# A change to a kernel

A Trainium2 kernel in raw Bass. Each change is traced through the code before it is run; then its result is given, and at the end why.

## The inputs

From the reference program:

~~~python
D_MODEL = 1024
BATCH = 1
SEQ = 512
DEPTH = 2
N_A = DEPTH // 2
N_B = DEPTH - N_A
POOL_WINDOWS = (2, 4, 8, 16)
POOL_GROUP = D_MODEL // len(POOL_WINDOWS)
N_HEADS = 16
HEAD_DIM = 64
N_KV_GROUPS = 4
HEADS_PER_GROUP = N_HEADS // N_KV_GROUPS
CMP_STRIDE = 16
CMP_LEN = 2 * CMP_STRIDE
CMP_HIDDEN = 128
SLC_BLOCK = 64
N_SELECT = 16
WINDOW = 512
Q_BLOCK = 64
N_BRANCH = 3
ROPE_THETA = 500000.0
ROT_DIM = HEAD_DIM // 4
D_FF = 2816
CONV_W = 3
PLE_DIM = 256
EPS = 1e-6
NEG = -1e30
FORCE_SCORE = 1e4
N_Q_HEADS = 8
N_KV_HEADS = 2
GROUP = N_Q_HEADS // N_KV_HEADS
WINDOW_2 = 128
ATTN_BLOCK = WINDOW_2
Q_WIDTH = N_Q_HEADS * HEAD_DIM
KV_WIDTH = N_KV_HEADS * HEAD_DIM
NUM_BUCKETS = 32
MAX_DISTANCE = 128
CONV_CHANNELS = D_MODEL // 2
CONV_WIDTH = 31
EVEN_IN = Q_WIDTH + 2 * KV_WIDTH + 2 * CONV_CHANNELS
EVEN_CAT = Q_WIDTH + CONV_CHANNELS
LRU_WIDTH = D_MODEL
LRU_HEADS = 8
LRU_BLOCK = LRU_WIDTH // LRU_HEADS
LRU_CONV_WIDTH = 4
RG_LRU_C = 8.0
RMS_EPS = 1e-6
LN_EPS = 1e-5
def setup_inputs(seed=0):
    out = dict(first_inputs(seed))
    for name, value in second_inputs(seed + 1).items():
        if name != "x":
            out[name + "_2"] = value
    return out
def setup_inputs(seed=0):
    import zlib
    import numpy as np
    out = dict(_drawn_inputs(seed))
    spreads = {}
    factors = {'norm_kv': 4.431,
     'cmp_pos_k': 8.0,
     'ffn_conv_b': 2.669,
     'norm_ple': 5.079,
     'norm_ffn1_2': 4.685,
     'norm_mix_2': 3.375,
     'norm_ffn2_2': 5.568,
     'attn_sinks_2': 27.675,
     'conv_ln_g_2': 22.066,
     'conv_ln_b_2': 22.727,
     'gate_a_b_2': 47.764,
     'gate_x_b_2': 31.503,
     'norm_final_2': 22.041,
     'conv_b_b_2': 8.0,
     'lru_conv_b_2': 4.387,
     'rel_bias_2': 3.17}
    for name, (base, spread) in spreads.items():
        noise = np.random.default_rng([zlib.crc32(name.encode()), seed]).standard_normal(out[name].shape)
        drawn = base * np.exp(spread * noise) if base else spread * noise
        out[name] = jnp.asarray(drawn.astype(out[name].dtype))
    for name, factor in factors.items():
        out[name] = (out[name] * factor).astype(out[name].dtype)
    return out
~~~

## The kernel

This version passes the check below. Parts that the changes do not touch are left out, as marked.

~~~python
from contextlib import ExitStack
import concourse.bass as bass
import numpy as np
from concourse import mybir
F32 = mybir.dt.float32
F32R = mybir.dt.float32r
BF16 = mybir.dt.bfloat16
I32 = mybir.dt.int32
ALU = mybir.AluOpType
ACT = mybir.ActivationFunctionType
AX = mybir.AxisListType.X
P = 128
T = 512
NT = T // P
D = 1024
ND = D // P
DFF = 2816
NF = DFF // P
HALF_F = NF // 2
SLOT = 16
# ... lines 21 to 24 left out
QK_SCALE = HD ** -0.5
# ... lines 26 to 31 left out
TAPS = 31
PAD = 3
CC = 4
BLOCK_F = 383
MAGIC = 12582912.0
TWO_PI = float(2 * np.pi)
PI32 = 3.1415925
C1 = 6.28125
C2 = float(np.float32(np.floor((TWO_PI - C1) * 2 ** 20) / 2 ** 20))
C3 = float(np.float32(TWO_PI - C1 - C2))
# ... lines 42 to 73 left out
PREPS = ["up0", "ple0", "kv", "up1", "ple1", "final1", "up2", "mixe", "up3", "up4", "mixo", "up5", "final2"]
GAIN = {"up0": "ffn0", "ple0": "ple0", "kv": "kv", "up1": "ffn1", "ple1": "ple1", "up2": "ffn2", "mixe": "mixe",
        "up3": "ffn3", "up4": "ffn4", "mixo": "mixo", "up5": "ffn5"}
PREP_OF = {n: i for i, n in enumerate(PREPS)}
H_COUNT = {}
_at = 0
for _name in PREPS:
    H_COUNT[_name] = _at
# ... lines 82 to 89 left out
STAGE_ORDER = []
# ... lines 91 to 97 left out
NEXT_PREP = {"pool": "up0", "down0": "ple0", "ple0": "kv", "wout0": "up1", "down1": "ple1", "ple1": "final1",
             "final1": "up2", "down2": "mixe", "wout1": "up3", "down3": "up4", "down4": "mixo", "wout2": "up5",
             "down5": "final2"}
BAND = P + CS
# ... lines 102 to 104 left out
ROPE_FREE = [FREE0["kproj"] + 5 + _r for _r in range(4)] + [None] + [FREE0["qproj"] + 1 + _r for _r in range(8)]
# ... lines 106 to 109 left out
T_ORDER = (0, 2, 3, 1)
USES = ((0,), (1,), (2, 3))
SLOTS = 4
CS_BANKS = (2, 3, 4, 7)
FLIP_BANKS = (1, 2, 7, 3)
ACC_BANKS = {1: 5, 2: 6}
Q_BANKS = (0, 1, 6)
# ... lines 117 to 123 stand in the diff
for _t in range(TAPS - 1 - FIRST_TAPS):
    TAP_STEPS += [(1, FIRST_TAPS + _t), (2, _t)]
TAP_STEPS += [(2, _t) for _t in range(TAPS - 1 - FIRST_TAPS, TAPS - 1)]
TAP_STEPS += [(CC - 1, _t) for _t in range(PE_TAPS, TAPS)]
TAP_PLACE = {_s: _i for _i, _s in enumerate(TAP_STEPS)}
IN_BANK = sum(EIN_TAPS.values()) + 6
MOVED_AT = {_c: 1 + max(_i for _i, _s in enumerate(TAP_STEPS[:IN_BANK]) if _s[0] == _c) for _c in (1, 2)}
# ... lines 131 to 140 left out
def pairs(eng, n, body, peel=0):
    if n > 2:
        for i in range(peel):
            body(i)
        with eng.Fori(peel, n - 1) as i:
            body(i)
        body(n - 1)
    else:
        for i in range(n):
            body(i)
def build(nc, a, stop_after=None):
    with ExitStack() as ctx:
        def sb(name, shape, dt=F32, to=ctx):
            return to.enter_context(nc.sbuf_tensor(name, shape, dt))
        def sem(name):
            return ctx.enter_context(nc.semaphore(name))
# ... lines 157 to 161 left out
        with ExitStack() as part:
            eprobs = [sb(f"eprobs{i}", [P, NT, 2 * P], to=part) for i in range(3)]
            eturned = [sb(f"eturned{i}", [P, 7 * P], to=part) for i in range(3)]
        h_hi = sb("h_hi", [P, ND, T], F32R)
# ... lines 166 to 170 left out
        rs = sb("rs", [P, T])
# ... lines 172 to 175 left out
        sq = sb("sq", [P, T])
        silu_g = sb("silu_g", [P, T])
# ... lines 178 to 180 left out
        eps = sb("eps", [P, 2])
# ... lines 182 to 199 left out
        with ExitStack() as part:
# ... lines 201 to 228 left out
            with ExitStack() as sub:
                rcos = sb("rcos", [P, T], to=sub)
                rsin = sb("rsin", [P, T], to=sub)
            o_f = [sb(f"o_f{i}", [P, T], to=part) for i in range(2)]
        with ExitStack() as part:
            beyond_act = sb("beyond_act", [P, 2 * NF * T], to=part)
            g_hi = sb("g_hi", [P, EARLY, T], F32R, to=part)
            g_lo = sb("g_lo", [P, EARLY, T], F32R, to=part)
            rs_one = sb("rs_one", [P, T], to=part)
            eps_ones = sb("eps_ones", [P, P], to=part)
# ... lines 239 to 244 stand in the diff
                relb = sb("relb", [32, 8], to=sub)
                onehot = sb("onehot", [32, BLOCK_F + 1], to=sub)
                outside = sb("outside", [8, BLOCK_F + 1], to=sub)
                diag = sb("diag", [8, BLOCK_F + 1], to=sub)
                flip = sb("flip", [P, P], to=sub)
# ... lines 250 to 254 left out
            glu = sb("glu", [P, CC, TAPS - 1 + T], to=part)
            cy = sb("cy", [P, CC, T], to=part)
# ... lines 257 to 272 left out
        bank = [ctx.enter_context(nc.psum_tensor(f"bank{i}", [P, T], F32)) for i in range(8)]
        STAT, CONV_A, CONV_G, MISC, LN = 4, 5, 6, 7, 7
# ... lines 275 to 284 left out
        h_hi_done, h_lo_done = sem("h_hi_done"), sem("h_lo_done")
        sq_done, sq_added = sem("sq_done"), sem("sq_added")
        stat_done, root_done, rs_done = sem("stat_done"), sem("root_done"), sem("rs_done")
        seeded, tapped, silu_done, hid_done = sem("seeded"), sem("tapped"), sem("silu_done"), sem("hid_done")
        act_hi_done, act_lo_done = sem("act_hi_done"), sem("act_lo_done")
# ... lines 290 to 298 left out
        h2_hi_done, h2_lo_done = sem("h2_hi_done"), sem("h2_lo_done")
# ... lines 300 to 314 left out
        qk_done, max_done, nmax_done, exp_done = sem("qk_done"), sem("max_done"), sem("nmax_done"), sem("exp_done")
        fac_done, turned = sem("fac_done"), sem("turned")
        kept_a, pv_done = sem("kept_a"), sem("pv_done")
        o_hi_done, o_lo_done = sem("o_hi_done"), sem("o_lo_done")
        e_loaded, diag_mm, diag_vec, diag_out, diag_in, flipped, bias_kept = (
# ... lines 320 to 326 stand in the diff
        ln_mm, ln_vec, ln_sq, ln_act, ln_hi, ln_lo = (
            sem(n) for n in ("ln_mm", "ln_vec", "ln_sq", "ln_act", "ln_hi", "ln_lo"))
# ... lines 329 to 333 left out
        gel_done, y_done, y_hi, y_lo, e_norm, glu_zero = (sem(n) for n in ("gel_done", "y_done", "y_hi", "y_lo", "e_norm", "glu_zero"))
        out_ready, stored = sem("out_ready"), sem("stored")
        fold_set, sq_sum_two = sem("fold_set"), hid[:, 1]
        def input_of(n, k):
            return (g_hi[:, k], g_lo[:, k]) if n == 2 and k < EARLY else (h_hi[:, k], h_lo[:, k])
# ... lines 339 to 344 stand in the diff
            return vec[:, at:at + 1] if isinstance(at, int) else vec[:, bass.ds(at, 1)]
        enabled = STAGE_ORDER if stop_after is None else STAGE_ORDER[:STAGE_ORDER.index(stop_after) + 1]
        n_jobs = max([J0[s] + JOBS_OF[s] for s in enabled if s in J0])
# ... lines 348 to 351 left out
        def _(sp):
# ... lines 353 to 381 left out
            def load_all(stage):
                n = JOBS_OF[stage]
                if n < 8 or stage == "ple0":
                    for q in range(n):
                        load(stage, q, q)
                        if (stage, q) == ("kproj", 1):
# ... lines 388 to 394 stand in the diff
            for stage in enabled:
                if stage == "pool":
# ... lines 397 to 402 left out
                if stage in ("down0", "down1"):
                    l = int(stage[-1])
                    sp.wait_ge(hid_done, NF * (l + 1))
# ... lines 406 to 429 left out
        def _(pe):
# ... lines 431 to 458 left out
            def stats_of_both(stage):
                pe.wait_ge(fold_set, 2)
                pe.wait_ge(sq_added, 9 * (PREP_OF[stage] + 1))
# ... lines 462 to 464 left out
            def up(n):
                stage = f"up{n}"
                def body(i):
                    for u in range(2):
                        f, slot = 2 * i + u, (J0[stage] + u) % 2
                        pe.wait_ge(w_lo_done, J0[stage] + f + 1)
                        for g in range(2):
                            pe.wait_ge(acc_free, FREE0[stage] + 2 * f + g - 3)
                            for k in range(ND):
                                if u == 0 and g == 0:
                                    pe.wait_ge(h_lo_done, H_COUNT[stage] + k + 1)
# ... lines 476 to 482 stand in the diff
                stage, nxt = f"down{n}", NEXT_PREP[f"down{n}"]
                pe.wait_ge(acc_free, FREE0[stage] - 2)
                def body(i):
                    for u in range(4):
                        m, half, slot = 2 * i + u // 2, u % 2, (J0[stage] + u) % 2
# ... lines 488 to 500 stand in the diff
                def body(i):
                    for u in range(2):
# ... lines 503 to 505 left out
                        for k in range(ND):
                            if u == 0:
                                pe.wait_ge(h_lo_done, H_COUNT[stage] + k + 1)
                            mm = three(bank[2 * u][:], *tile_of(slot, k), h_hi[:, k], h_lo[:, k], k == 0, k == ND - 1)
                        mm.then_inc(seg_done, 1)
                        if isinstance(i, int) and m == 0:
# ... lines 512 to 660 left out
            def attention():
# ... lines 662 to 669 left out
                def qk(u, i):
                    s, b, g = unit(u)
                    t = T_ORDER[i]
                    n, cols = (t + 1) * P, slice(t * P, (t + 1) * P)
                    if u == 0 and i == 0:
                        pe.wait_ge(k_done, 8)
                        pe.wait_ge(k_hi_done, 16)
                        pe.wait_ge(k_lo_done, 8)
                        pe.wait_ge(acc_free, FREE0["qproj"] + 8)
                    if b == 0 and i == 0 and s < 12:
                        pe.wait_ge(q_lo_done, s + 1)
                    if b == 0 and i == 0 and s >= 12:
                        pe.wait_ge(cos_mul, 13 + s - 11)
                    if u >= 1:
                        pe.wait_ge(u_exp, 4 * (u - 1) + i + 1)
                    elif i == 1:
                        pe.wait_ge(cs_vec, CS_SHIFTED)
                    out = bank[t][:, 0:n]
                    pe.matmul(out, oq[:, s, cols], kst[:, b, g, 0, 0:n], start=True, stop=False)
                    pe.matmul(out, oq[:, s, cols], kst[:, b, g, 1, 0:n], start=False, stop=False)
                    pe.matmul(bank[t][:, cols], mask_bf[:, 0], mask_bf[:, 1], start=False, stop=True).then_inc(u_qk, 1)
                def turn(u, x):
                    n = 3 * u + x
                    if x == 0:
                        pe.wait_ge(u_scaled, NT * (u + 1))
                    if n >= 2:
                        pe.wait_ge(u_lo, n - 1)
                    else:
                        pe.wait_ge(cs_lo, n + 1)
                    for kb in USES[x]:
                        for t in range(kb, NT):
                            at, to = t * (t + 1) // 2 * P + kb * P, use_at(x, kb) + (t - kb) * P
                            mm = pe.transpose(bank[4 + n % 2][:, to:to + P], probs[u % 3][:, at:at + P], ident[:])
                    mm.then_inc(u_turned, 1)
                def pv(u, x):
                    s, b, g = unit(u)
                    n, out = 3 * u + x, bank[6 + s % 2]
                    if b == 0 and x == 0 and s >= 2:
                        pe.wait_ge(o_sum, s - 1)
                    if n == 0:
                        pe.wait_ge(acc_free, FREE0["vproj"] + NT)
                        pe.wait_ge(cs_lo, NT)
                    pe.wait_ge(u_lo, n + 1)
                    for kb in USES[x]:
                        at = n % SLOTS * T + use_at(x, kb)
                        wide = slice(at, at + (NT - kb) * P)
                        pe.matmul(out[:, kb * P:T], vst[:, kb, b, g], p_hi_ring[:, wide], start=b == 0 and kb == 0, stop=False)
                        mm = pe.matmul(out[:, kb * P:T], vst[:, kb, b, g], p_lo_ring[:, wide], start=False, stop=False)
                    mm.then_inc(u_pv, 1)
# ... lines 719 to 725 left out
                for u in range(UNITS + 4):
                    now, back, last = u < UNITS, 2 <= u < UNITS + 2, 3 <= u < UNITS + 3
# ... lines 728 to 751 left out
            def even():
# ... lines 753 to 780 left out
                def qk(u, t):
                    r, half = u // 2, u % 2
                    lo, n = (0, P) if t == 0 else ((t - 1) * P, 2 * P)
                    cols = slice(2 * P - n, 2 * P)
                    if u == 0 and t == 0:
# ... lines 786 to 794 stand in the diff
                def turn(u, x):
                    if x == 0:
                        pe.wait_ge(e_norm, 4 * (u + 1))
                    if u >= 1:
                        pe.wait_ge(kept_a, 2 * (u - 1) + x + 1)
                    elif x == 0:
                        pe.wait_ge(v_kept, 2)
                    else:
                        pe.wait_ge(y_tap, MOVED_AT[1])
                    for kb in (2 * x, 2 * x + 1):
                        for t in range(kb, min(kb + 2, NT)):
                            to, at = (kb % 2 * 2 + t - kb) * P, P if t == kb else 0
                            mm = pe.transpose(bank[4 + x][:, to:to + P], eprobs[u % 3][:, t, at:at + P], ident[:])
                    mm.then_inc(turned, 1)
                def pv(u, x):
                    r, half = u // 2, u % 2
                    if half == 0 and x == 0:
                        if r:
                            pe.wait_ge(o_lo_done, ND + r)
                        else:
                            pe.wait_ge(y_tap, MOVED_AT[2])
                    pe.wait_ge(kept_a, 2 * u + x + 1)
                    for kb in (2 * x, 2 * x + 1):
                        n, at = min(2, NT - kb) * P, x * 4 * P + kb % 2 * 2 * P
                        mm = pe.matmul(bank[6][:, kb * P:kb * P + n], vz[:, half, kb], eturned[u % 3][:, at:at + n],
                                       start=half == 0 and kb == 0, stop=half == 1 and kb == NT - 1, skip_group_check=True)
                    mm.then_inc(pv_done, 1)
                def taps(first, last):
                    for tap in range(first, min(last, PE_TAPS)):
                        if tap == 0:
                            pe.wait_ge(taps_made, 1)
                            pe.wait_ge(glu_zero, 1)
                            pe.wait_ge(glu_done, CC)
                        mm = pe.matmul(bank[MISC][:], tap_diag[:, tap], glu[:, CC - 1, tap:tap + T], start=tap == 0,
                                       stop=tap == PE_TAPS - 1)
                        if tap == PE_TAPS - 1:
                            mm.then_inc(y_made, 1)
                def layer_sums(i):
                    if i == 0:
                        pe.wait_ge(y_tap_first, TAPS - 1)
                        pe.wait_ge(y_tap, len(TAP_STEPS))
                    else:
                        pe.wait_ge(ln_vec, CC)
                    for c in range(CC):
                        if i:
                            pe.wait_ge(ln_sq, c + 1)
                        mm = pe.matmul(bank[LN][:], ones[:], (cy[:, c], squares_of[c])[i], start=c == 0, stop=c == CC - 1)
                    mm.then_inc(ln_mm, 1)
                made = 0
# ... lines 844 to 870 stand in the diff
                stage = "wout1"
                j = J0[stage]
                pe.wait_ge(w_lo_done, j + 1)
                for part, chunks in enumerate((range(CC, ND), range(CC))):
                    for n in range(2):
                        for k in chunks:
                            if n == 0:
                                if part == 0:
                                    pe.wait_ge(ln_lo, k - CC + 1)
# ... lines 880 to 887 left out
            def odd():
                def lru_gates(c):
                    if c == 0:
                        pe.wait_ge(w_lo_done, J0["lgate"] + 2)
                        pe.wait_ge(root_done, PREP_OF["mixo"] + 1)
# ... lines 893 to 954 left out
        def _(act):
# ... lines 956 to 1196 left out
            def attention():
# ... lines 1198 to 1235 left out
                for u in range(UNITS + 6):
                    now, back = u < UNITS, 2 <= u < UNITS + 2
# ... lines 1238 to 1266 left out
            def even():
                def first_products(start, end):
# ... lines 1269 to 1278 stand in the diff
                    if c == 0:
                        root("mixe")
# ... lines 1281 to 1283 left out
                    if 1 <= c < 4:
                        act.wait_ge(glu_done, c)
                        to = cy[:, 0] if c == 1 else bank[ACC_BANKS[c - 1]][:]
                        act.activation(to, glu[:, c - 1, TAPS - 1:], ACT.Identity, bias=col("cb_b", c - 1),
                                       scale=col("cb_w", (TAPS - 1) * CC + c - 1)).then_inc(y_seed, 1)
                    if c >= 1:
                        first_products(6 * (c - 1), 6 * c)
                act.activation(ident_r[:], ident[:], ACT.Copy).then_inc(ident_kept, 1)
                for i in range(4):
                    act.wait_ge(flipped, i + 1)
                    act.activation(eb_hi[:, 2 * i:2 * i + 2].rearrange("p h s -> p (h s)"), bank[FLIP_BANKS[i]][:], ACT.Copy,
                                   scale=1.0 / QK_SCALE).then_inc(bias_hi, 1)
# ... lines 1296 to 1298 left out
                for half in range(2):
                    cols = slice(half * HD, (half + 1) * HD)
                    act.activation(vz[:, half, :, cols], bank[4][:].rearrange("p (t q) -> p t q", t=NT)[:, :, cols], ACT.Copy)\
                        .then_inc(v_kept, 1)
# ... lines 1303 to 1313 stand in the diff
                    act.wait_ge(turned, 2 * u + x + 1)
                    if u >= 3:
                        act.wait_ge(pv_done, 2 * (u - 3) + x + 1)
                    at, n = x * 4 * P, E_SPANS[x]
                    act.activation(eturned[u % 3][:, at:at + n], bank[4 + x][:, 0:n], ACT.Copy).then_inc(kept_a, 1)
# ... lines 1319 to 1354 stand in the diff
            def odd():
                def split_gate_weights(g):
                    j = J0["lgate"] + g
                    act.wait_ge(w_loaded[j % 2], 16 * (j // 2 + 1))
                    act.activation(lg_hi[g][:], w_raw[j % 2][:, 0:ND * P], ACT.Copy).then_inc(w_hi_done, 1)
                def seed(c):
                    act.wait_ge(acc_free, FREE0["rec"] + c + 1)
                    act.activation(rc[:, c], taps_in[:, c % 2, PAD:], ACT.Identity, bias=col("lru_b", c),
                                   scale=col("lru_w", 3 * ND + c)).then_inc(r_seed, 1)
                def hi_of_rec(c):
                    act.wait_ge(r_tap, 3 * c + 3)
                    act.activation(r_hi[:, c], rc[:, c], ACT.Copy).then_inc(rc_hi, 1)
                def gates_of(c):
                    for g, (to, bias) in enumerate(((ra, "ga_b"), (ri, "gx_b"))):
                        act.wait_ge(lgate_done, 2 * c + g + 1)
                        act.activation(to[:, c], bank[4 + (2 * c + g) % 4][:], ACT.Sigmoid, bias=col(bias, c)).then_inc(g_sig, 1)
# ... lines 1371 to 1471 left out
        def _(dve):
# ... lines 1473 to 1597 left out
            def down(n):
# ... lines 1599 to 1601 left out
                def body(i):
# ... lines 1603 to 1633 left out
            def ple(l):
# ... lines 1635 to 1649 left out
                for m in range(ND):
                    u = m % 2
                    dve.wait_ge(seg_done, s0 + 2 * m + 1)
                    dve.tensor_tensor(ple_t[:, u], bank[2 * u][:], rs[:], ALU.mult).then_inc(acc_free, 1)
# ... lines 1654 to 1657 left out
                    add_to_x(nxt, m, ple_t[:, u], 1.0)
                    if 1 <= m < ND - 1:
# ... lines 1660 to 1667 stand in the diff
                    for m in range(EARLY, ND):
                        lo_of_two(m)
            def key_lo(m):
                dve.wait_ge(h2_hi_done, m + 1)
# ... lines 1672 to 1699 stand in the diff
                    dve.wait_ge(trig_step, 11)
                    dve.tensor_scalar(ang[3][:], ang[3][:], PI32, -PI32, ALU.min, ALU.max).then_inc(trig_step, 1)
            def rope_start(r, acc):
                if r >= 2:
                    dve.wait_ge(roped, r - 1)
                if r < 5:
                    dve.tensor_tensor(hid[:, r % 2], acc, rs[:], ALU.mult).then_inc(acc_free, 1)
                else:
                    dve.scalar_tensor_tensor(out=hid[:, r % 2], in0=acc, scalar=QK_SCALE, in1=rs[:], op0=ALU.mult,
# ... lines 1709 to 1933 left out
            def even():
                tapped_now = 0
                def conv_taps(count, end=2 * (TAPS - 1)):
                    nonlocal tapped_now
                    count = min(count, end - tapped_now)
                    for i in range(tapped_now, tapped_now + count):
                        c, tap = TAP_STEPS[i]
                        if (c, tap - 1) in TAP_PLACE:
                            dve.wait_ge(y_tap, TAP_PLACE[c, tap - 1] + 1)
                        else:
                            dve.wait_ge(glu_zero, 1)
                            dve.wait_ge(glu_done, c + 1)
                            dve.wait_ge(y_seed, c + 1)
                        held = c in ACC_BANKS and i < MOVED_AT[c]
                        acc = bank[ACC_BANKS[c]][:] if held else cy[:, c]
                        out = acc if held and i < MOVED_AT[c] - 1 else cy[:, c]
                        dve.scalar_tensor_tensor(out=out, in0=glu[:, c, tap:tap + T], scalar=col("cb_w", tap * CC + c),
                                                 in1=acc, op0=ALU.mult, op1=ALU.add).then_inc(y_tap, 1)
                    tapped_now += count
                dve.memset(glu[:, :, 0:TAPS - 1], 0.0).then_inc(glu_zero, 1)
                for q in range(6):
# ... lines 1955 to 1966 left out
                    if q == 4:
                        dve.wait_ge(e_loaded, 16 * 5)
                        dve.wait_ge(diag_mm, 1)
                        dve.tensor_tensor(diag[:], bank[MISC][0:8, 0:BLOCK_F + 1], outside[:], ALU.add).then_inc(diag_vec, 1)
# ... lines 1971 to 1975 left out
                for half in range(2):
                    rows = slice(half * HD, (half + 1) * HD)
                    dve.tensor_tensor(kz[rows, half], bank[0][rows], rs[rows], ALU.mult).then_inc(k_kept, 1)
# ... lines 1979 to 1986 left out
                conv_taps(6)
                dve.wait_ge(seg_done, SEG0["einv"] + 2)
                dve.tensor_tensor(hid[:, 0], bank[4][:], rs[:], ALU.mult).then_inc(acc_free, 1)
# ... lines 1990 to 1999 stand in the diff
                        dve.tensor_scalar(st[:, 1], st[:, 0], QK_SCALE, nsinks[:, u:u + 1], ALU.mult, ALU.min).then_inc(nmax_done, 1)
                def factor(u):
                    st = estat[:, u % 2]
                    dve.wait_ge(exp_done, 5 * (u + 1))
                    if u >= 2:
                        dve.wait_ge(e_norm, 4 * (u - 1))
                    dve.tensor_tensor(st[:, 2], st[:, 2], st[:, 0], ALU.add).then_inc(fac_done, 1)
                    dve.wait_ge(fac_done, 2 * u + 1)
                    dve.reciprocal(st[:, 3], st[:, 2]).then_inc(fac_done, 1)
                def keep_o(r):
                    dve.wait_ge(o_hi_done, ND + r + 1)
                    dve.tensor_tensor(e_lo[:, r], bank[6][:], e_hi[:, r].bitcast(F32), ALU.subtract)\
# ... lines 2012 to 2045 stand in the diff
            def lam_factors():
                lam = vec[:, VC["lam"]:VC["lam"] + ND]
                count = 0
                def step(ins):
                    nonlocal count
                    ins.then_inc(lam_vec, 1)
                    count += 1
                    dve.wait_ge(lam_vec, count)
                step(dve.scalar_tensor_tensor(out=lt[:, 0], in0=lam, scalar=-1.0, in1=lam, op0=ALU.mult, op1=ALU.max))
                dve.wait_ge(lam_act, 1)
                step(dve.tensor_scalar(lt[:, 2], lt[:, 1], 2.0, None, ALU.add))
# ... lines 2057 to 2202 left out
        def _(pool):
            def clear(prep):
                n = PREP_OF[prep]
                if n:
                    pool.wait_ge(stat_done, n)
# ... lines 2208 to 2213 stand in the diff
            def squares(prep):
                clear(prep)
                for m in range(ND):
                    add(prep, m)
            def squares_of_both():
                clear("final1")
# ... lines 2220 to 2225 stand in the diff
                    pool.wait_ge(sq_done, done + 2 * m + 2)
                    pool.wait_ge(sq_added, added + 2 * m + 2)
                    pool.tensor_tensor(sq_sum_two, sq_sum_two, silu_g[:], ALU.add).then_inc(sq_added, 1)
            def split_hidden(n):
                def body(i):
                    for u in range(2):
                        f = 2 * i + u
                        pool.wait_ge(act_hi_done, NF * n + f + 1)
                        pool.tensor_tensor(act_lo[:, f], hid[:, u], act_hi[:, f].bitcast(F32), ALU.subtract)\
                            .then_inc(act_lo_done, 1)
                pairs(pool, NF // 2, body)
            def down(n):
                prep = NEXT_PREP[f"down{n}"]
# ... lines 2239 to 2256 left out
            def attention():
# ... lines 2258 to 2278 left out
                for u in range(UNITS + 6):
                    if 1 <= u <= UNITS:
                        s, b, g = unit(u - 1)
                        st = stat4[:, (u - 1) % 2]
# ... lines 2283 to 2287 left out
                        for t in T_ORDER:
                            at, n = t * (t + 1) // 2 * P, (t + 1) * P
                            e = probs[(u - 1) % 3][:, at:at + n]
                            pool.tensor_scalar(e, e, st[:, 3, t:t + 1], 1.0, ALU.mult, ALU.mult).then_inc(u_scaled, 1)
# ... lines 2292 to 2296 left out
            def even():
                pool.wait_ge(h_lo_done, H_COUNT["mixe"] + 1)
                pool.memset(kz[:], 0.0).then_inc(zeroed, 1)
                pool.memset(vz[:], 0.0).then_inc(zeroed, 1)
                at = VC["cb_w"] + CC - 1
                taps = vec[:, at:at + CC * (PE_TAPS - 1) + 1:CC].unsqueeze(2).broadcast_to([P, PE_TAPS, P])
                pool.tensor_tensor(tap_diag[:], ident[:].unsqueeze(1).broadcast_to([P, PE_TAPS, P]), taps, ALU.mult)\
# ... lines 2304 to 2306 left out
                pool.wait_ge(y_seed, 1)
                for tap in range(TAPS - 1):
# ... lines 2309 to 2315 stand in the diff
                        e = eprobs[u % 3][:, t, P if t == 0 else 0:]
                        pool.tensor_scalar(e, e, estat[:, u % 2, 3, t:t + 1], 1.0, ALU.mult, ALU.mult).then_inc(e_norm, 1)
                pool.wait_ge(ln_mm, 2)
            def odd():
# ... lines 2320 to 2329 left out
                def decayed(c):
                    pool.wait_ge(l_ra, c + 1)
                    pool.tensor_scalar(ra[:, c], ra[:, c], -1.0, 1.0, ALU.mult, ALU.add).then_inc(l_decay, 1)
# ... lines 2333 to 2384 left out
    half = HD // 8
# ... lines 2386 to 2398 left out
        count = np.minimum(np.arange(BAND) + 1, w).astype(np.float32)
# ... lines 2400 to 2467 left out
    kv = a["w_kv"]
# ... lines 2469 to 2481 left out
    glu = np.stack([ga, gb], 1).transpose(0, 2, 1, 3, 4).reshape(4, P, SLOT * P)
# ... lines 2483 to 2519 left out
~~~

## The check

Each version is built for the chip and then run in the instruction-level simulator with its race detector on. The run must end, and the outputs must be finite and agree with the reference within bounds. A version can fail by a data race, a semaphore race, a deadlock, NaN or inf, wrong values, a read of memory that it has not written, or a refusal by the build. The simulator fills memory that was never written with NaN and refuses most reads of bytes that still belong to an earlier tile.

## Change 1, to the kernel above

~~~diff
--- before.py
+++ after.py
@@ -117,7 +117,8 @@
 E_UNITS = 8
 E_SPANS = (4 * P, 3 * P)
 PE_TAPS = 21
-TAPS_AT, TAPS_EACH, LN_AT = 0, 6, (5, 7)
+TAPS_AT, TAPS_EACH, LN_AT, SEED_AT = 0, 7, (4, 6), 3
+SCORE_AT = ((0, 0, P), (0, P, 2 * P), (1, 0, 2 * P), (1, 2 * P, 2 * P))
 UNITS = 2 * NH
 FIRST_TAPS, EIN_TAPS = 8, {2: 8, 3: 8, 4: 8, 5: 7}
 TAP_STEPS = [(1, _t) for _t in range(FIRST_TAPS)]
@@ -239,6 +240,8 @@
             eps_two = sb("eps_two", [P, 1], to=part)
             gain_two = sb("gain_two", [P, ND], to=part)
         with ExitStack() as part:
+            with ExitStack() as sub:
+                tap_parts = sb("tap_parts", [P, 6, T], to=sub)
             e_hi = sb("e_hi", [P, ND, T], F32R, to=part)
             with ExitStack() as sub:
                 ebias = sb("ebias", [P, 8, 2 * P], to=sub)
@@ -320,7 +323,8 @@
             sem(n) for n in ("e_loaded", "diag_mm", "diag_vec", "diag_out", "diag_in", "flipped", "bias_kept"))
         glu_sig, glu_done, y_seed, y_tap, y_tap_first, y_made = (
             sem(n) for n in ("glu_sig", "glu_done", "y_seed", "y_tap", "y_tap_first", "y_made"))
-        y_part, part_of_tap = sem("y_part"), (sq[:], silu_g[:])
+        y_part = sem("y_part")
+        part_of_tap = [tap_parts[:, i] for i in range(6)]
         v_turned = sem("v_turned")
         bias_hi, ident_kept, taps_made, zeroed = sem("bias_hi"), sem("ident_kept"), sem("taps_made"), sem("zeroed")
         k_kept, v_kept = sem("k_kept"), sem("v_kept")
@@ -339,6 +343,9 @@
         partner_of = (sq_sum, sq)
         query_of = [qr[c % 3][:] for c in range(ND - 1)] + [taps_in[:, 0, PAD:]]
         y_of = [hid[:, 0], hid[:, 1], sq[:], silu_g[:], taps_in[:, 0, PAD:], taps_in[:, 1, PAD:], hid[:, 0], hid[:, 1]]
+        def score_of(u, t):
+            b, at, n = SCORE_AT[t]
+            return bank[2 * (u % 2) + b][:, at:at + n]
         squares_of = (hid[:, 0], hid[:, 1], sq[:], silu_g[:])
         def col(name, m):
             at = VC[name] + m
@@ -388,7 +395,7 @@
                             load_attention_tables()
                         for r in SWAPS.get((stage, q), ()):
                             swap_halves(r)
-                        if stage == "ple0" and q == 4 and "kproj" in enabled:
+                        if stage == "ple0" and q == 3 and "kproj" in enabled:
                             sp.dma_start(pos_i[:], a["positions"].broadcast_to([P, T])).then_inc(pos_loaded, 16)
                 else:
                     pairs(sp, n // 2, lambda i: [load(stage, 2 * i + u, u) for u in range(2)])
@@ -476,7 +483,7 @@
                                 mm = three(bank[2 * u + g][:], *tile_of(slot, g * ND + k), *input_of(n, k),
                                            k == 0, k == ND - 1)
                             mm.then_inc(seg_done, 1)
-                            if isinstance(i, int) and 2 * f + g == (1 if n == 0 else 0):
+                            if isinstance(i, int) and 2 * f + g == (1 if n in (0, 2) else 0):
                                 (stats_of_both if n == 2 else stats)(stage)
                 pairs(pe, NF // 2, body, peel=1)
             def down(n):
@@ -488,13 +495,17 @@
                         pe.wait_ge(w_lo_done, J0[stage] + 4 * i + u + 1)
                         if half == 0:
                             pe.wait_ge(x_ready, x_before(nxt) + m - 1)
-                        pe.wait_ge(act_lo_done, NF * n + HALF_F * (half + 1) + 1)
+                        piece_by_piece = isinstance(i, int) and i == 0 and u == 1
+                        if not piece_by_piece:
+                            pe.wait_ge(act_lo_done, NF * n + HALF_F * (half + 1) + 1)
                         for k in range(HALF_F):
                             kk = half * HALF_F + k
+                            if piece_by_piece:
+                                pe.wait_ge(act_lo_done, NF * n + kk + 2)
                             mm = three(bank[u // 2][:], *tile_of(slot, k), act_hi[:, kk], act_lo[:, kk],
                                        kk == 0, kk == NF - 1)
                         mm.then_inc(seg_done, 1)
-                pairs(pe, ND // 2, body)
+                pairs(pe, ND // 2, body, peel=1)
             def ple(l):
                 stage = f"ple{l}"
                 pe.wait_ge(x_ready, x_before(stage) + ND - 1)
@@ -786,9 +797,9 @@
                         pe.wait_ge(bias_kept, 4)
                         pe.wait_ge(ident_kept, 1)
                         pe.wait_ge(k_kept, 2)
-                    if u >= 1:
-                        pe.wait_ge(exp_done, 5 * (u - 1) + t + 1)
-                    out = bank[t][:, 0:n]
+                    if u >= 2 and t % 2 == 0:
+                        pe.wait_ge(exp_done, 5 * (u - 2) + t + 2)
+                    out = score_of(u, t)
                     pe.matmul(out, ident_r[:], eb_hi[:, u, cols], start=True, stop=False)
                     pe.matmul(out, ident_r[:], eb_lo[:, u, cols], start=False, stop=False)
                     pe.matmul(out, eq[:, r, t * P:(t + 1) * P], kz[:, half, lo:lo + n], start=False, stop=True).then_inc(qk_done, 1)
@@ -844,27 +855,18 @@
                 for u in range(E_UNITS + 3):
                     now, back, last = u < E_UNITS, 2 <= u < E_UNITS + 2, u >= 3
                     if now:
-                        qk(u, 0)
-                        qk(u, 1)
+                        for t in range(NT):
+                            qk(u, t)
                     if u == 0:
                         turn_values()
-                    if back:
-                        turn(u - 2, 0)
-                    if last:
-                        pv(u - 3, 0)
-                    if u >= TAPS_AT:
-                        taps(made, made + TAPS_EACH // 2)
-                        made += TAPS_EACH // 2
-                    if now:
-                        qk(u, 2)
-                        qk(u, 3)
-                    if back:
-                        turn(u - 2, 1)
-                    if last:
-                        pv(u - 3, 1)
-                    if u >= TAPS_AT:
-                        taps(made, made + TAPS_EACH - TAPS_EACH // 2)
-                        made += TAPS_EACH - TAPS_EACH // 2
+                    for x in range(2):
+                        if back:
+                            turn(u - 2, x)
+                        if last:
+                            pv(u - 3, x)
+                        count = TAPS_EACH // 2 + x * (TAPS_EACH % 2)
+                        taps(made, made + count)
+                        made += count
                     if u in LN_AT:
                         layer_sums(LN_AT.index(u))
             def even_output():
@@ -1269,10 +1271,9 @@
                     for tap in range(start, end):
                         if tap == 0:
                             act.wait_ge(glu_zero, 1)
-                            act.wait_ge(sq_added, 9 * (PREP_OF["mixe"] + 1))
-                        if tap >= 2:
-                            act.wait_ge(y_tap_first, tap - 1)
-                        act.activation(part_of_tap[tap % 2], glu[:, 0, tap:tap + T], ACT.Copy, scale=col("cb_w", tap * CC))\
+                        if tap >= 6:
+                            act.wait_ge(y_tap_first, tap - 5)
+                        act.activation(part_of_tap[tap % 6], glu[:, 0, tap:tap + T], ACT.Copy, scale=col("cb_w", tap * CC))\
                             .then_inc(y_part, 1)
                 for c in range(6):
                     split_w(J0["ein"] + c + 1)
@@ -1303,11 +1304,13 @@
                 def exps(u):
                     st = estat[:, u % 2]
                     act.wait_ge(nmax_done, u + 1)
+                    if u == 0:
+                        act.wait_ge(y_tap_first, TAPS - 1)
                     if u >= 3:
                         act.wait_ge(turned, 2 * (u - 2))
                     for t in range(NT):
                         n = P if t == 0 else 2 * P
-                        act.activation(eprobs[u % 3][:, t, 2 * P - n:], bank[t][:, 0:n], ACT.Exp, bias=st[:, 1, t:t + 1],
+                        act.activation(eprobs[u % 3][:, t, 2 * P - n:], score_of(u, t), ACT.Exp, bias=st[:, 1, t:t + 1],
                                        scale=QK_SCALE, accum_out=st[:, 2, t:t + 1]).then_inc(exp_done, 1)
                     act.activation(st[:, 0], st[:, 1], ACT.Exp, bias=sinks[:, u:u + 1]).then_inc(exp_done, 1)
                 def keep(u, x):
@@ -1319,36 +1322,34 @@
                 def silu_of(c):
                     act.wait_ge(ln_vec, CC + 2 + c)
                     act.activation(cy[:, c], cy[:, c], ACT.Silu, bias=col("ln_b", c), scale=col("ln_g", c)).then_inc(ln_act, 1)
+                def cast_of(c):
+                    act.wait_ge(ln_act, 2 + c)
+                    act.activation(e_hi[:, CC + c], cy[:, c], ACT.Copy).then_inc(ln_hi, 1)
                 for u in range(E_UNITS + 4):
                     now, back = u < E_UNITS, 2 <= u < E_UNITS + 2
-                    if back:
-                        keep(u - 2, 0)
                     if u >= 5 and u % 2 == 1:
                         r = (u - 5) // 2
                         act.wait_ge(pv_done, 4 * (r + 1))
                         act.activation(e_hi[:, r], bank[6][:], ACT.Copy).then_inc(o_hi_done, 1)
+                    if u == SEED_AT:
+                        act.wait_ge(y_made, 1)
+                        act.activation(cy[:, CC - 1], bank[MISC][:], ACT.Identity, bias=col("cb_b", CC - 1)).then_inc(y_seed, 1)
+                    if back:
+                        keep(u - 2, 0)
+                        keep(u - 2, 1)
                     if u == LN_AT[1] + 1:
-                        silu_of(0)
-                    if back:
-                        keep(u - 2, 1)
+                        act.wait_ge(ln_mm, 2)
+                        act.activation(rs[:], bank[LN][:], ACT.Sqrt, bias=eps[:, 1:2], scale=1.0 / (CC * P)).then_inc(ln_act, 1)
                     if now:
                         exps(u)
-                    if u == LN_AT[0] - 2:
-                        act.wait_ge(y_made, 1)
-                        act.activation(cy[:, CC - 1], bank[MISC][:], ACT.Identity, bias=col("cb_b", CC - 1)).then_inc(y_seed, 1)
                     if u == LN_AT[0] + 1:
                         for c in range(CC):
                             act.wait_ge(ln_vec, c + 1)
                             act.activation(squares_of[c], cy[:, c], ACT.Square).then_inc(ln_sq, 1)
-                    if u == LN_AT[1]:
-                        act.wait_ge(ln_mm, 2)
-                        act.activation(rs[:], bank[LN][:], ACT.Sqrt, bias=eps[:, 1:2], scale=1.0 / (CC * P)).then_inc(ln_act, 1)
-                    if u == LN_AT[1] + 1:
-                        for c in range(CC):
-                            if c:
-                                silu_of(c)
-                            act.wait_ge(ln_act, 2 + c)
-                            act.activation(e_hi[:, CC + c], cy[:, c], ACT.Copy).then_inc(ln_hi, 1)
+                    if u in (LN_AT[1] + 2, LN_AT[1] + 3):
+                        for c in (0, 1) if u == LN_AT[1] + 2 else (2, 3):
+                            silu_of(c)
+                            cast_of(c)
             def lam_exp():
                 act.wait_ge(lam_vec, 1)
                 act.activation(lt[:, 1], lt[:, 0], ACT.Exp, scale=-1.0).then_inc(lam_act, 1)
@@ -1660,8 +1661,7 @@
                         split_w(j0 + m + 2)
                     if l == 0:
                         key_lo(m)
-                        if 2 <= m < 6:
-                            angles(m - 2)
+                        angles(m)
                     elif m < EARLY:
                         lo_of_two(m)
                 if l == 1:
@@ -1672,28 +1672,30 @@
                 dve.scalar_tensor_tensor(out=h2_lo[:, m], in0=x[:, m], scalar=col("kv", m),
                                          in1=h2_hi[:, m].bitcast(F32), op0=ALU.mult, op1=ALU.subtract).then_inc(h2_lo_done, 1)
             def angles(part):
-                if part == 0:
+                if part == 1:
                     dve.memset(kcT[:], 0.0).then_inc(trig_step, 1)
                     dve.memset(taps_in[:, :, PAD:], 0.0).then_inc(cmp_vec, 1)
-                if part == 1:
+                if part == 2:
                     dve.wait_ge(pos_loaded, 16)
                     dve.tensor_copy(ang[0][:], pos_i[:]).then_inc(trig_step, 1)
                     dve.wait_ge(trig_step, 2)
                     dve.tensor_scalar(ang[1][:], ang[0][:], col("freq", 0), None, ALU.mult).then_inc(trig_step, 1)
+                if part == 3:
                     dve.wait_ge(trig_step, 3)
                     dve.tensor_scalar(ang[0][:], ang[1][:], 1.0 / TWO_PI, MAGIC, ALU.mult, ALU.add).then_inc(trig_step, 1)
                     dve.wait_ge(trig_step, 4)
                     dve.tensor_scalar(ang[0][:], ang[0][:], -MAGIC, None, ALU.add).then_inc(trig_step, 1)
-                if part == 2:
-                    for i, c in enumerate((C1, C2, C3)):
+                for i, c in enumerate((C1, C2, C3)):
+                    if part == 4 + i // 2:
                         dve.wait_ge(trig_step, 5 + i)
                         dve.scalar_tensor_tensor(out=ang[2 if i == 2 else 1][:], in0=ang[0][:], scalar=-c, in1=ang[1][:],
                                                  op0=ALU.mult, op1=ALU.add).then_inc(trig_step, 1)
-                if part == 3:
+                if part == 6:
                     dve.wait_ge(trig_step, 8)
                     dve.tensor_scalar(ang[2][:], ang[2][:], PI32, -PI32, ALU.min, ALU.max).then_inc(trig_step, 1)
                     dve.wait_ge(trig_step, 9)
                     dve.tensor_scalar(ang[0][:], ang[2][:], np.pi / 2, -TWO_PI, ALU.is_gt, ALU.mult).then_inc(trig_step, 1)
+                if part == 7:
                     dve.wait_ge(trig_step, 10)
                     dve.scalar_tensor_tensor(out=ang[3][:], in0=ang[2][:], scalar=np.pi / 2, in1=ang[0][:], op0=ALU.add,
                                              op1=ALU.add).then_inc(trig_step, 1)
@@ -1990,10 +1992,9 @@
                 split_w(J0["wout1"])
                 def maxima(u, ts):
                     st = estat[:, u % 2]
+                    dve.wait_ge(qk_done, 4 * u + ts[-1] + 1)
                     for t in ts:
-                        dve.wait_ge(qk_done, 4 * u + t + 1)
-                        dve.tensor_reduce(st[:, 0, t:t + 1], bank[t][:, 0:P if t == 0 else 2 * P], AX, ALU.max, negate=True)\
-                            .then_inc(max_done, 1)
+                        dve.tensor_reduce(st[:, 0, t:t + 1], score_of(u, t), AX, ALU.max, negate=True).then_inc(max_done, 1)
                     if NT - 1 in ts:
                         dve.wait_ge(max_done, 4 * u + 4)
                         dve.wait_ge(diag_vec, 2)
@@ -2012,34 +2013,30 @@
                         .then_inc(o_lo_done, 1)
                 for u in range(E_UNITS + 4):
                     now = u < E_UNITS
+                    limit = len(TAP_STEPS) if u >= SEED_AT else 2 * (TAPS - 1)
+                    if u >= 5 and u % 2 == 1:
+                        keep_o((u - 5) // 2)
                     if now:
                         maxima(u, (0, 1))
-                    all_taps = len(TAP_STEPS) if u >= LN_AT[0] - 1 else 2 * (TAPS - 1)
-                    if u >= 5 and u % 2 == 1:
-                        conv_taps(1, all_taps)
-                        keep_o((u - 5) // 2)
-                        conv_taps(3, all_taps)
-                    else:
-                        conv_taps(4, all_taps)
-                    if now:
+                        conv_taps(1, limit)
                         maxima(u, (2, 3))
-                    conv_taps(4, all_taps)
-                    if now:
-                        factor(u)
-                    if u == LN_AT[0]:
-                        conv_taps(len(TAP_STEPS), len(TAP_STEPS))
+                    if u == LN_AT[0] + 1:
                         dve.wait_ge(ln_mm, 1)
                         for c in range(CC):
                             dve.scalar_tensor_tensor(out=cy[:, c], in0=bank[LN][:], scalar=-1.0 / (CC * P), in1=cy[:, c],
                                                      op0=ALU.mult, op1=ALU.add).then_inc(ln_vec, 1)
-                    if u == LN_AT[1]:
+                    if u == LN_AT[1] + 1:
                         dve.wait_ge(ln_act, 1)
                         dve.reciprocal(rs[:], rs[:]).then_inc(ln_vec, 1)
+                    conv_taps(7 if u < LN_AT[0] else len(TAP_STEPS), limit)
+                    if now:
+                        factor(u)
+                    if u == LN_AT[1] + 1:
                         dve.wait_ge(ln_vec, CC + 1)
                         for c in range(CC):
                             dve.tensor_tensor(cy[:, c], cy[:, c], rs[:], ALU.mult).then_inc(ln_vec, 1)
-                    if u == LN_AT[1] + 1:
-                        for c in range(CC):
+                    if u in (LN_AT[1] + 2, LN_AT[1] + 4):
+                        for c in (0, 1) if u == LN_AT[1] + 2 else (2, 3):
                             dve.wait_ge(ln_hi, c + 1)
                             dve.tensor_tensor(e_lo[:, CC + c], cy[:, c], e_hi[:, CC + c].bitcast(F32), ALU.subtract)\
                                 .then_inc(ln_lo, 1)
@@ -2208,6 +2205,8 @@
                 pool.memset(sq_sum[:], 0.0).then_inc(sq_added, 1)
             def add(prep, m):
                 n = PREP_OF[prep]
+                if prep == "kv":
+                    pool.wait_ge(h2_lo_done, m + 1)
                 pool.wait_ge(sq_done, ND * n + m + 1)
                 pool.wait_ge(sq_added, 9 * n + m + 1)
                 pool.tensor_tensor(sq_sum[:], sq_sum[:], sq[:], ALU.add).then_inc(sq_added, 1)
@@ -2220,6 +2219,8 @@
                 pool.memset(sq_sum_two, 0.0).then_inc(sq_added, 1)
                 done, added = ND * PREP_OF["final1"], 9 * PREP_OF["final1"]
                 for m in range(ND):
+                    if m == ND - 1:
+                        pool.wait_ge(h_lo_done, H_COUNT["up2"] + ND)
                     pool.wait_ge(sq_done, done + 2 * m + 1)
                     pool.wait_ge(sq_added, added + 2 * m + 1)
                     pool.tensor_tensor(sq_sum[:], sq_sum[:], sq[:], ALU.add).then_inc(sq_added, 1)
@@ -2309,7 +2310,7 @@
                     pool.wait_ge(y_part, tap + 1)
                     if tap:
                         pool.wait_ge(y_tap_first, tap)
-                    pool.tensor_tensor(cy[:, 0], cy[:, 0], part_of_tap[tap % 2], ALU.add).then_inc(y_tap_first, 1)
+                    pool.tensor_tensor(cy[:, 0], cy[:, 0], part_of_tap[tap % 6], ALU.add).then_inc(y_tap_first, 1)
                 for u in range(E_UNITS):
                     pool.wait_ge(fac_done, 2 * u + 2)
                     for t in range(NT):
~~~

### Trace

1. Hunks in order.
- Constants: `TAPS_EACH` 7, `LN_AT` (4, 6), `SEED_AT` 3, `SCORE_AT`.
- `tap_parts`, six 2 KiB pieces overlaid on `e_hi`, replaces `sq`/`silu_g` as `part_of_tap`.
- `score_of` packs one unit's scores in two PSUM banks.
- The positions DMA moves to q == 3; up2 stats go one segment later.
- `down` is peeled, with piecewise `act_lo_done` waits.
- The PE `even` loop is reordered and `exp_done` waits change.
- ACT: product ring of six, `exps`, `keep`, seed and layer-norm order.
- DVE: `angles` spread over m, `maxima`, `conv_taps`, norm order.
- Pool: new waits on `h2_lo_done` and `h_lo_done`, ring index.

2. Score geometry. t=0 takes columns 0..127 of bank b=0 and t=1 takes 128..383. In bank b=1, t=2 takes 0..255 and t=3 takes 256..511, ending exactly at 2 KiB. Even u uses banks 0 and 1, odd u banks 2 and 3. The widths 128, 256, 256, 256 match `n`. Does `start=True` for t=1 damage t=0? The Trainium skill's PSUM page says first_mm clears bits and keeps data, and t=0 has already issued its `stop=True` matmul. No later matmul adds to t=0, so its data stays.

3. Bank collisions. Could DVE read t=0 while PE writes t=1 in that bank? `dve.wait_ge(qk_done, 4 * u + ts[-1] + 1)` gives 2 for (0, 1) and 4 for (2, 3) at u=0, so both writers of the bank are finished. ACT reads after `nmax_done`, which follows `max_done` 4u+4. PE at u=2, t=0 waits `exp_done` 2 (exps t=0,1) and at t=2 waits 4 (t=2,3). At u=7 these are 27 and 29, matching unit 5's base of 25. Odd t shares the bank just cleared. The two engines never meet in one bank.

4. First use of banks. Unit 0 writes banks 0 and 1 after `bias_kept` 4, `ident_kept` and `k_kept` 2. Unit 1 writes banks 2 and 3 with no `exp_done` wait. The flip readers of banks 2 and 3 are covered by `bias_kept` 4. These waits in `qk(0, 0)` precede every score write in both versions.

5. Conv bookkeeping. TAP_STEPS holds 8 + 44 + 8 + 9 = 69; `IN_BANK` is 31 + 6 = 37, so `MOVED_AT` is 37 and 36, and the DVE has issued 37 before unit 0. Each trip adds 1 + 7: 45, 53, then 60 at u=2 by `limit`. At u=3 step 60 is (3, 21), which waits `y_seed` 4. Can ACT give it? ACT at u=3 first waits `y_made` 1. PE taps run 7, 14, 21 over u=0, 1, 2, so `y_made` rises at the end of PE trip 2. That trip needs `exp_done` 4 and `e_norm` 4, both from unit 0. ACT seeds before `keep(1, ...)` and `exps(3)`, so no cycle. DVE reaches 68 at u=3 and 69 at u=4, and `layer_sums(0)` at PE u=4 needs 69.

6. Attention handshakes. ACT u=2: `keep(0, 0)` and `keep(0, 1)` need `turned` 1 and 2 from PE trip 2, whose scores need only exps(0). In trip 3, `turn(1, 0)` needs `e_norm` 8 and `kept_a` 1. ACT u=5 waits `pv_done` 4, from PE trip 4 before its layer sums. DVE `keep_o(0)` opens trip 5; PE `pv(2, 0)` in trip 5 waits `o_lo_done` ND+1, which only needs ACT's opening copy. Trip 7 repeats this with r=1: `turn(5, 1)` follows `pv(4, 0)`, while ACT copies bank 6 ahead of its `keep(5, ...)`. PE ends at u=10 with pv(7, ...), and r=3 is kept at u=11. Progress holds.

7. Layer norm. DVE centres at u=5 after `ln_mm` 1, giving `ln_vec` 4. ACT squares after exps(5); maxima(5) precede centring, so exps(5) is not blocked. `layer_sums(1)` at u=6 needs `ln_sq` 4. ACT takes the root at u=7 after both keeps and before exps(7); DVE waits `ln_act` 1 after maxima(7), makes `ln_vec` 5, then factor(7) waits `exp_done` 40, reachable since `nmax_done` 8 is set. The products give 6..9. silu c waits 6+c and cast c waits `ln_act` 2+c. DVE subtracts at u=8 and u=10; ACT casts at u=8 and u=9. All four `ln_lo` increments occur.

8. `tap_parts`. Is a piece overwritten while Pool reads it? Tap 6 waits `y_tap_first` 1, which is the read of tap 0; tap 29 waits 24, the read of tap 23, same piece 5. All 30 products are issued over c=1..5. The pieces cover 12288 of `e_hi`'s 16384 bytes. `e_hi` is first written at u >= 5, after ACT's `y_tap_first` 30 wait at u=0. Is an older tenant live? The base appears to be act's region, read last by down2, and ACT writes only after `glu_done` 1, derived from the later ein matmuls; `act_hi`'s allocation is left out. The removed `sq_added` wait guarded `sq`, which this ring no longer writes; the squares that do write it come at u=5, after `y_tap_first` 30.

9. `down`. Old half 1 waited NF*n + 23; the new one waits kk + 2, from 13 to 23. Half 0's old 12 shows the same offset of one. Wherever that extra increment falls, kk + 2 implies at least kk + 1 pieces, and the final value is the old one. Trip 0 is static, Fori runs 1..2, then body(3). Nothing is lost.

10. `angles`. Counts: part 1 gives 1; part 2 gives 2, 3; part 3 gives 4, 5; part 4 waits 5, 6 and gives 6, 7; part 5 gives 8; part 6 gives 9, 10; part 7 gives 11, 12. m runs 0..7, so every part runs once. Does the earlier `pos_i` DMA hit live activations? With two weight slots, load 3 would follow job 1's split, itself after PE freed down0's last job. The body of `load` and the place of `pos_i` are left out; nothing printed contradicts this.

11. Pool waits. `add("kv", m)` needs `key_lo(m)`, which needs `h2_hi_done` m+1. A square waiting for the previous add needs only an earlier `key_lo`. For final1, m=7 waits up2's eight low parts; PE's first up2 segment already waits for all eight. The later stats call follows that segment. ACT's order inside these preps is left out; no printed line closes a cycle.

12. Weighing. No fault follows from a printed line. The riskiest new accesses are the shared score banks, closed by `dve.wait_ge(qk_done, 4 * u + ts[-1] + 1)` and `pe.wait_ge(exp_done, 5 * (u - 2) + t + 2)`. What remains is the unseen placement of `pos_i`, `kcT` and `ang`, where a data race would be the likeliest trouble. The forecast is a pass.

Verdict before the run: it passes the check (chance of passing: 80 in 100).

### Result

The version passed the check. It also gave the right result on a Trainium2 chip.

## Why change 1 passed

A near version failed with a data race:

~~~text
RaceCondition: Single-core race (core 0)
WRITE(eprobs0) without proper synchronization with prior op READ(h_hi) which is PE instruction #7206, but this WRITE is only synchronized with PE instructions through #7203.
Prior Instruction I-6121 :  PE Matmult out=[dt.float32@bank0_set:[[512, 128], [1, 512]]] in=[dt.float32r@h_hi_set:[[4096, 128], [1, 512]], dt.float32r@w_lo0_set:[[2048, 128], [1, 128]]] start_tensor_calc=False stop_tensor_calc=False tile_size=(128, 128) tile_position=(0, 0) 
[cut]
~~~

From that version to this one:

~~~diff
--- before.py
+++ after.py
@@ -241,4 +241,6 @@
             gain_two = sb("gain_two", [P, ND], to=part)
         with ExitStack() as part:
+            with ExitStack() as sub:
+                tap_parts = sb("tap_parts", [P, 6, T], to=sub)
             e_hi = sb("e_hi", [P, ND, T], F32R, to=part)
             with ExitStack() as sub:
@@ -323,5 +325,5 @@
             sem(n) for n in ("glu_sig", "glu_done", "y_seed", "y_tap", "y_tap_first", "y_made"))
         y_part = sem("y_part")
-        part_of_tap = [eprobs[i][:, 2 * j:2 * j + 2].rearrange("p t s -> p (t s)") for i in range(3) for j in range(2)]
+        part_of_tap = [tap_parts[:, i] for i in range(6)]
         v_turned = sem("v_turned")
         bias_hi, ident_kept, taps_made, zeroed = sem("bias_hi"), sem("ident_kept"), sem("taps_made"), sem("zeroed")
~~~

The easiest place to break was the home of the six tap products. `first_products` writes them on ACT from c = 1, while `ein` matmuls may still be reading `h_hi`.

The near version put the products in `eprobs`. Its `ExitStack` closes before `h_hi` is allocated, so they share bytes. The message names exactly that pair: WRITE(eprobs0) against a PE READ(h_hi) at #7206, with the write ordered only through #7203. `glu_done` reports finished GLU pieces; it does not cover later matmuls on the same `h_hi`.

Here `part_of_tap = [tap_parts[:, i] for i in range(6)]` uses 12288 bytes at the start of the region that `e_hi` takes next (16384 bytes), away from `h_hi`. Inside the ring, `act.wait_ge(y_tap_first, tap - 5)` holds each rewrite until Pool has read that piece. At u == 0, `act.wait_ge(y_tap_first, TAPS - 1)` puts all 30 reads before ACT's first `e_hi` write at u = 5.

The later `eprobs` writes in `exps` come after `nmax_done`. The rule, that a write must be ordered after every earlier read of the same bytes, comes from the message and the allocation code.

The trace in hindsight. Step 8 checked the ring waits and the `y_tap_first` 30 wait before `e_hi`. It never considered the overlay with `h_hi`, the one that failed nearby.

Step 5 is false in "8 + 44 + 8 + 9 = 69": `range(PE_TAPS, TAPS)` is 21..30, ten steps, so the total is 70. Hence "69 at u=4" and "needs 69" should both read 70; the DVE has 68 after u=3 and finishes all 70 at u=4, so the conclusion stands.

Steps 5 (37 taps before unit 0), 8 (the older tenant of the bytes), 10 (place of `pos_i`) and 11 (ACT order) rested on left-out lines. The pass settles these doubts for the simulator, and the chip gave the right result.

To carry over. When a scratch ring moves onto another buffer's bytes, list every tenant of those bytes from the `ExitStack` scopes, and check that the ring's first write is ordered after the last earlier read of each, not only after the reads of its own source.
